# A change to a kernel

A Trainium2 kernel in raw Bass. Each change is traced through the code before it is run; then its result is given, and at the end why.

## The inputs

From the reference program:

~~~python
D_MODEL = 1024
BATCH = 1
SEQ = 1024
DEPTH = 1
DEC_BATCH = 8
DEC_SEQ = 8
PAST_LEN = 8192
PAGE_SIZE = 128
N_MEM = 256
MEM_HEADS = 4
MEM_DH = D_MODEL // MEM_HEADS
RET_HEADS = 4
RET_W = D_MODEL // 2
RET_DV = RET_W // RET_HEADS
RET_DK = RET_DV // 2
RET_QK = RET_HEADS * RET_DK
RET_CHUNK = 128
ROPE_BASE = 10000.0
RWKV_N = 64
RWKV_W = D_MODEL - RET_W
RWKV_HEADS = RWKV_W // RWKV_N
LORA_W = 64
LORA_A = 64
LORA_G = 128
LNX_EPS = 64e-5
N_RET_COLS = 2 * RET_QK + 2 * RET_W
N_RWKV_COLS = 3 * RWKV_W + LORA_W + LORA_A + LORA_G
N_IN_COLS = N_RET_COLS + N_RWKV_COLS
N_GROUPS = 4
EXP_PER_GROUP = 8
N_EXPERTS = N_GROUPS * EXP_PER_GROUP
TOP_K = 2
D_EXPERT = D_MODEL // 2
MOE_BLOCK = 128
EPS = 1e-6
kernel_name = 'hymba_retnet_rwkv7_hmoe_step'
~~~

The reference program's inputs, by name, type and shape:

~~~text
x_prompt: float32 [1, 1024, 1024]
x_sample: float32 [8, 8, 1024]
mem_prompt: float32 [1, 256, 1024]
state_ret: float32 [1, 8, 4, 64, 128]
state_rwkv: float32 [1, 8, 8, 64, 64]
state_shift: float32 [1, 8, 1792]
cache_mem_k: float32 [1, 8, 256, 4, 256]
cache_mem_v: float32 [1, 8, 256, 4, 256]
g_mix: float32 [1, 1024]
w_in: float32 [1, 1024, 3328]
ret_gn: float32 [1, 512]
rwkv_mu: float32 [1, 1792]
rwkv_w0: float32 [1, 512]
rwkv_w2: float32 [1, 64, 512]
rwkv_a0: float32 [1, 512]
rwkv_a2: float32 [1, 64, 512]
rwkv_g2: float32 [1, 128, 512]
rwkv_k_k: float32 [1, 512]
rwkv_k_a: float32 [1, 512]
rwkv_r_k: float32 [1, 8, 64]
rwkv_lnx_w: float32 [1, 512]
rwkv_lnx_b: float32 [1, 512]
w_out: float32 [1, 1024, 1024]
g_mem_q: float32 [1, 1024]
g_mem_kv: float32 [1, 1024]
w_mq: float32 [1, 1024, 1024]
w_mk: float32 [1, 1024, 1024]
w_mv: float32 [1, 1024, 1024]
w_mo: float32 [1, 1024, 1024]
g_ffn: float32 [1, 1024]
w_group_router: float32 [1, 1024, 4]
b_group_router: float32 [1, 4]
w_expert_router: float32 [1, 1024, 32]
b_expert_router: float32 [1, 32]
w_e_gate: float32 [1, 32, 1024, 512]
w_e_up: float32 [1, 32, 1024, 512]
w_e_down: float32 [1, 32, 512, 1024]
g_final: float32 [1024]
~~~

## The kernel

This version passes the check below. Parts that the changes do not touch are left out, as marked.

~~~python
from contextlib import ExitStack
import numpy as np
import concourse.bass as bass
from concourse import mybir
ALU = mybir.AluOpType
ACT = mybir.ActivationFunctionType
AX = mybir.AxisListType
F32 = mybir.dt.float32
I32 = mybir.dt.int32
U32 = mybir.dt.uint32
P = 128
D = 1024
# ... lines 13 to 16 left out
NT = SEQ // P
# ... lines 18 to 21 left out
RH, RDK, RDV = 4, 64, 128
RQK, RW = RH * RDK, RH * RDV
WH, WN = 8, 64
WW = WH * WN
LW, LA, LG = 64, 64, 128
NRET = 2 * RQK + 2 * RW
NRW = 3 * WW + LW + LA + LG
NIN = NRET + NRW
NG, EPG = 4, 8
NE = NG * EPG
DE = 512
# ... lines 33 to 112 left out
def phase_project(core, PS):
    nc, d, sem = core.nc, core.dram, core.sem
    S_ = lambda n: sem("pj_" + n)
# ... lines 116 to 120 left out
    with ExitStack() as ctx:
        sb = lambda n, s, t=F32: ctx.enter_context(nc.sbuf_tensor("pj_" + n, s, t))
# ... lines 123 to 128 left out
        with nc.Block() as block:
            @block.sync
            def _(sp):
# ... lines 132 to 143 left out
                sp.dma_start(d["proj"][0:1, NRET:NIN], d["zero_row"][:]).then_inc(S_("zero_stored"), 16)
# ... lines 145 to 153 left out
            def _(v):
                def split_w(c, par):
                    v.wait_ge(S_("w_high"), c + 1)
                    v.tensor_tensor(w_lo[:, par], w[:, par], as_f32(w_hi[:, par]), ALU.subtract).then_inc(S_("w_split"), 1)
# ... lines 158 to 188 left out
            def _(act):
# ... lines 190 to 194 left out
                def store(c, t):
# ... lines 196 to 198 left out
                    act.copy(out[:, b], PS[:, 4 + b, 0:W]).then_inc(S_("banked"), 1)
                    act.wait_ge(S_("banked"), TILES * c + t + BUFS + 1)
                    act.dma_start(d["proj"][t * P + 1:t * P + 1 + P, bass.ds(c * W, W)], out[:, b]).then_inc(S_(f"stored{b}"), 16)
                def split_w(n, par):
                    act.wait_ge(S_(f"w_loaded{par}"), 16 * n + 16)
                    act.copy(w_hi[:, par], w[:, par]).then_inc(S_("w_high"), 1)
# ... lines 205 to 257 left out
def phase_mixers(core, PS):
    nc, d, sem = core.nc, core.dram, core.sem
    OQ, OV, OG = 0, 2 * RQK, 2 * RQK + RW
    OR = NRET
    OK, OVW, OH = OR + WW, OR + 2 * WW, OR + 3 * WW
    PR, HP, RP = 2, WH // 2, RH // 2
    A_, R_, B_, K_ = range(4)
    IN_CHUNK, RET_MASK, CUM_I, CUM_X = range(4)
    LSC = -0.5 * float(np.exp(-0.5))
    with ExitStack() as ctx:
        sb = lambda n, s, t=F32: ctx.enter_context(nc.sbuf_tensor("mx_" + n, s, t))
        pin, prev = sb("pin", [P, 2, NIN]), sb("prev", [P, NRW])
        rope = sb("rope", [P, 2, 2 * RH, 32])
        mu = sb("mu", [P, NRW])
# ... lines 272 to 274 left out
        wa, g2 = sb("wa", [P, WW]), sb("g2", [LG, WW])
        ident, i64 = sb("ident", [P, P]), sb("i64", [P, WN])
        lev = sb("lev", [P, LEVELS, CH])
        mset = sb("mset", [P, 2, 4, P])
        after = sb("after", [P, P])
        chunk, dbias, cdec, seq = sb("chunk", [P, 2 + DB]), sb("dbias", [P, 2, 5]), sb("cdec", [P, 2, RP]), sb("seq", [P, DB])
# ... lines 281 to 283 left out
        loT, hgT = sb("loT", [P, P]), sb("hgT", [P, P])
        sg = sb("sg", [P, 2, WW])
# ... lines 286 to 292 stand in the diff
        M4 = sb("M4", [P, 2, PR, HP, 2, CH])
        X = sb("X", [P, PR, HP, CH])
# ... lines 295 to 298 left out
        y, yq, tb = sb("y", [P, WW]), sb("yq", [P, WW]), sb("tb", [P, WW])
        o_w, o_r = sb("o_w", [P, WW]), sb("o_r", [P, RW])
        qk, qkt, qkT = sb("qk", [P, 2 * RH, 64]), sb("qkt", [P, 2 * RH, 32]), sb("qkT", [P, 4, P])
        att = sb("att", [P, PR, RP, P])
        S, St = sb("S", [P, RP, RDV]), sb("St", [P, RP, RDV])
        ro, rt = sb("ro", [P, RW]), sb("rt", [P, RW])
        bx = sb("bx", [P, WH, DB, WN])
        Sv = bx[0:WN].rearrange("p h b k -> p (h b k)").rearrange("p (b h k) -> p b h k", b=DB, h=WH)
        Us, Ss = sb("Us", [P, HP, DB, WN]), sb("Ss", [P, RP, DB, RDV])
        dg = pin[:, 1, 0:HP * DB * WN].rearrange("p (m b k) -> p m b k", m=HP, b=DB)
# ... lines 309 to 311 left out
        rows = [slice(0, CH), slice(CH, P)]
        hw = [slice(h * WN, (h + 1) * WN) for h in range(WH)]
        hv = [slice(h * RDV, (h + 1) * RDV) for h in range(RH)]
# ... lines 315 to 318 left out
        K_in = lambda j: pin[:, j % 2, OK:OK + WW]
        R_in = lambda j: pin[:, j % 2, OR:OR + WW]
        V_in = lambda j: pin[:, j % 2, OVW:OVW + WW]
        LAST = [LEVELS - 1, LEVELS_S - 1]
        S_ = lambda n: sem("mx_" + n)
        x_before = lambda i, l, g: 2 * (LEVELS - 1) * i + 2 * (l - 1) + g
        t_before = lambda i, l, g: 2 * LEVELS * i + 2 * l + g
        with nc.Block() as block:
            @block.sync
# ... lines 328 to 334 stand in the diff
                        sp.wait_ge(S_("tb_ready"), j - 1)
                    to = S_(f"loaded{j % 2}")
                    spans = [slice(0, P)] if j < NT else rows
                    for r in spans:
                        n = r.stop - r.start
                        sp.dma_start(pin[r, j % 2], d["proj"][j * P + 1:j * P + 1 + n, :]).then_inc(to, 16)
                        sp.dma_start(prev[r], d["proj"][j * P:j * P + n, OR:NIN]).then_inc(to, 16)
# ... lines 342 to 344 left out
                with nc.allow_non_contiguous_dma(reason="small rows, once"):
                    for dst, src in [(mu[:], wide_row(d["rwkv_mu"][0], NRW)),
                                     *[(V_[x], wide_row(d[x][0] if x != "rwkv_r_k" else d[x][0].rearrange("h n -> (h n)"), 512)) for x in names],
                                     (wa[0:LW], d["rwkv_w2"][0]), (wa[LW:P], d["rwkv_a2"][0]), (g2[:], d["rwkv_g2"][0]),
                                     (ident[:], d["ident"]), (i64[:], d["i64"]), (lev[:], d["lev"]), (mset[:, 0], d["mask_p"]),
                                     (mset[:, 1], d["mask_s"]), (after[:], d["after_s"]), (chunk[:, 0:2], d["chunk_p"]), (chunk[:, 2:], d["chunk_s"]),
# ... lines 351 to 357 left out
                with nc.allow_non_contiguous_dma(reason="states by head"):
                    for m in range(RP):
                        sp.dma_start(Ss[:, m], d["state_ret"][0, :, 2 * m:2 * m + 2].rearrange("b p k e -> (p k) b e")).then_inc(S_("Ss_loaded"), 16)
                sp.dma_start(d["blocks"][NE * P:NBLK * P, :], d["zero_row"][0:1, 0:D].broadcast_to([NOVER * P, D])).then_inc(S_("blocks_cleared"), 16)
                def store_ret(i):
                    sp.wait_ge(S_("o_r_ready"), i + 1)
                    sp.dma_start(d["mixed"][i * P:(i + 1) * P, 0:RW], o_r[:]).then_inc(S_("o_r_stored"), 16)
                def store_rwkv(i):
                    sp.wait_ge(S_("o_w_ready"), i + 1)
                    sp.dma_start(d["mixed"][i * P:(i + 1) * P, RW:D], o_w[:]).then_inc(S_("o_w_stored"), 16)
# ... lines 368 to 373 left out
                for r in rows:
                    sp.dma_start(prev[r.start:r.stop:DS, :], d["state_shift"][0]).then_inc(S_("shift_rows"), 16)
                store_ret(NT - 1)
                store_rwkv(NT - 2)
                sp.dma_start(d["out_shift_p"], d["proj"][SEQ:SEQ + 1, OR:NIN]).then_inc(S_("states_stored"), 16)
                sp.dma_start(d["out_shift_s"], d["proj"][SEQ + 1:SEQ + 1 + NS, OR:NIN].rearrange("(b s) n -> b s n", s=DS)[:, DS - 1, :]).then_inc(S_("states_stored"), 16)
# ... lines 380 to 382 left out
                for m in range(RP):
# ... lines 384 to 392 left out
                sp.wait_ge(S_("states_stored"), 16 * (3 + RP + HP + 1))
# ... lines 394 to 396 left out
            def loads_of(j):
                return 48 * (j // 2 + 1) if j < NT else 48 * (NT // 2) + 96
# ... lines 399 to 414 stand in the diff
                    lk(v.tensor_reduce(stk[:, 0, :], heads(t0[:]), AX.X, ALU.add))
                    v.tensor_scalar(stk[:, 1, :], stk[:, 0, :], 1e-24, 4.0, ALU.max, ALU.mult).then_inc(S_("kk_sum"), 1)
                def key_norm(j):
                    v.wait_ge(S_("kk_rn"), j + 1)
                    v.tensor_tensor(heads(kk[:]), heads(kk[:]), over(stk[:, 2, :], WN), ALU.mult).then_inc(S_("kk_ready"), 1)
                def turned_lora(j):
                    v.wait_ge(S_("loraT"), j + 1)
                    v.tensor_copy(loT[:], PS[:, 5, 0:P])
                    v.tensor_scalar(hgT[:], PS[:, 5, P:2 * P], 0.5, 0.5, ALU.mult, ALU.add).then_inc(S_("loraT_ready"), 1)
                def rates(j):
                    v.wait_ge(S_("rates"), j + 1)
                    v.tensor_tensor(sg[:, 0, :], PS[:, 6, :], V_["rwkv_w0"], ALU.add)
                    v.tensor_tensor(sg[:, 1, :], PS[:, 7, :], V_["rwkv_a0"], ALU.add).then_inc(S_("z_ready"), 1)
                def ret_gate(j):
                    v.wait_ge(S_("rg_tanh"), j + 1)
# ... lines 430 to 436 stand in the diff
                    lk(v.scalar_tensor_tensor(t1[:], sg[:, 1, :], -1.0, V_["rwkv_k_a"], ALU.add, ALU.mult))
                    v.scalar_tensor_tensor(kr[:], t1[:], 1.0, K_in(j), ALU.add, ALU.mult)
# ... lines 439 to 444 stand in the diff
                def operands(j):
                    st = stage[:, j % 2]
# ... lines 447 to 451 left out
                def ret_state(j):
                    v.wait_ge(S_("ret_done"), j + 1)
                    lk(v.tensor_tensor(St[:], S[:], PS[:, 5, 0:RP * RDV].rearrange("p (m e) -> p m e", m=RP), ALU.add))
                    v.tensor_tensor(S[:], St[:], over(cdec[:, 0, :], RDV), ALU.mult).then_inc(S_("S_ready"), 1)
                def ret_sum(j):
                    r = slice(0, P if j < NT else NS)
                    v.wait_ge(S_("ro_copied"), j + 1)
                    lk(v.tensor_reduce(str_[r, 0, :], heads(rt[r], RH), AX.X, ALU.add))
                    v.tensor_scalar(str_[r, 1, :], str_[r, 0, :], 4.0 / RDV, 4.0 * EPS, ALU.mult, ALU.add).then_inc(S_("ret_sum"), 1)
                def ret_out(j):
                    r = slice(0, P if j < NT else NS)
                    v.wait_ge(S_("ret_rn"), j + 1)
                    v.wait_ge(S_("rg_ready"), j + 1)
                    lk(v.tensor_tensor(heads(rt[r], RH), heads(ro[r], RH), over(str_[r, 2, :], RDV), ALU.mult))
                    if j >= 1:
                        v.wait_ge(S_("o_r_stored"), 16 * j)
                    v.tensor_tensor(o_r[r], rt[r], gr[r], ALU.mult).then_inc(S_("o_r_ready"), 1)
# ... lines 469 to 472 left out
                def masked(i, n):
                    v.wait_ge(S_("products"), 4 * i + n + 1)
                    v.tensor_tensor(M4[:, n // 2, n % 2].rearrange("p m x t -> p m (x t)"), PS[:, 4 + n, :].rearrange("p (m t) -> p m t", m=HP),
                                    mset[:, kind(i), IN_CHUNK, :].unsqueeze(1).to_broadcast([P, HP, P]), ALU.mult).then_inc(S_("masked"), 1)
# ... lines 477 to 480 left out
                def level(i, l):
                    for g in range(PR):
                        v.wait_ge(S_("X_done"), x_before(i, l, g) + 1)
                        v.tensor_tensor(X[:, g], PS[:, g, 0:HP * CH].rearrange("p (m t) -> p m t", m=HP),
                                        lev[:, l, :].unsqueeze(1).to_broadcast([P, HP, CH]), ALU.mult).then_inc(S_("X_ready"), 1)
                def state(i, c):
                    n = 2 * i + c
                    v.wait_ge(S_("U_products"), n + 1)
                    lk(v.tensor_tensor(Ut[:], U[:, n % 3], PS[:, c, 0:HP * WN].rearrange("p (m n) -> p m n", m=HP), ALU.add))
                    v.tensor_tensor(U[:, (n + 1) % 3], Ut[:], over(pc[:, i % 2, :, c], WN), ALU.mult).then_inc(S_("U_ready"), 1)
                def y_center(i):
# ... lines 492 to 494 left out
                    v.tensor_tensor(heads(y[:]), heads(y[:]), over(sty[:, 1, :], WN), ALU.subtract).then_inc(S_("y_centered"), 1)
# ... lines 496 to 498 left out
                    v.tensor_scalar(sty[:, 3, :], sty[:, 2, :], 1.0 / WN, LNX_EPS, ALU.mult, ALU.add).then_inc(S_("y_sum"), 1)
                def y_out(i):
# ... lines 501 to 507 stand in the diff
                def pair(i):
                    j = i + 1
                    turn_evict(i)
                    masked(i, 0)
                    masked(i, 1)
# ... lines 513 to 553 stand in the diff
                att_mask(0)
                decay(0)
                bonus_sum(0)
# ... lines 557 to 559 left out
                operands(0)
                ret_state(0)
                for i in range(NT - 1):
# ... lines 563 to 568 stand in the diff
                v.sem_inc(S_("bk"), 1)
                turn_evict(NT)
                masked(NT, 0)
# ... lines 572 to 576 left out
                level(NT, 1)
# ... lines 578 to 581 left out
                for m in range(HP):
                    ins = v.tensor_tensor(dg[:, m], i64[:].unsqueeze(1).to_broadcast([P, DB, WN]), over(pc[:, 0, m, :], WN), ALU.mult)
                    if m == 1:
                        level(NT, 2)
# ... lines 586 to 592 left out
                for m in range(RP):
# ... lines 594 to 600 left out
                ret_sum(NT)
                y_sum(NT)
                ret_out(NT)
                y_out(NT)
            @block.gpsimd
            def _(po):
                def rotary(j):
                    qin = pin[:, j % 2, OQ:OV].rearrange("p (h n) -> p h n", n=64)
# ... lines 609 to 615 left out
                    lk(po.tensor_tensor(qk[:, :, 0:32], qk[:, :, 0:32], qkt[:], ALU.subtract))
# ... lines 617 to 622 left out
                def ret_pow(j):
                    po.wait_ge(S_("ret_sum"), j + 1)
# ... lines 625 to 628 left out
                def ret_gain(j):
                    po.wait_ge(S_("rg_half"), j + 1)
                    po.tensor_tensor(gr[:], gr[:], V_["ret_gn"], ALU.mult).then_inc(S_("rg_ready"), 1)
                def y_terms(i):
                    po.wait_ge(S_("bonus"), i + 1)
# ... lines 634 to 640 stand in the diff
                    po.tensor_tensor(g, g, V_["rwkv_lnx_w"], ALU.mult).then_inc(S_("tb_ready"), 1)
                def spread_values(m):
                    for q in range(PR):
                        po.tensor_tensor(vx[:, q], pin[0:NS, 0, OV:OV + RW][:, hv[2 * m + q]].unsqueeze(1).to_broadcast([NS, DB, RDV]),
# ... lines 645 to 652 left out
                for i in range(NT):
                    rotary(i + 1)
                    ret_pow(i)
# ... lines 656 to 663 stand in the diff
                y_terms(NT)
                po.wait_ge(S_("Ss_products"), 1)
                spread_values(1)
                ret_pow(NT)
                y_pow(NT)
# ... lines 669 to 675 stand in the diff
                def ret_tanh(j):
                    act.wait_ge(S_(f"loaded{j % 2}"), loads_of(j))
                    if j >= 1:
                        act.wait_ge(S_("o_r_ready"), j)
                    act.activation(gr[:], pin[:, j % 2, OG:OG + RW], ACT.Tanh, scale=0.5).then_inc(S_("rg_tanh"), 1)
                def turned_qk(j):
                    act.wait_ge(S_("qkT"), j + 1)
                    act.copy(qkT[:].rearrange("p a t -> p (a t)"), PS[:, 4, :]).then_inc(S_("qkT_ready"), 1)
                def key_square(j):
                    act.wait_ge(S_("kk_raw"), j + 1)
                    act.activation(t0[:], kk[:], ACT.Square).then_inc(S_("kk_squared"), 1)
                def rates(j):
                    act.wait_ge(S_("z_ready"), j + 1)
# ... lines 689 to 697 stand in the diff
                    if j >= 1:
                        act.wait_ge(S_("operands"), j)
                    if j >= 2:
# ... lines 701 to 709 left out
                def ret_copy(j):
# ... lines 711 to 713 left out
                    o = PS[:, 6:8, 0:RP * RDV].rearrange("p q (m e) -> p q m e", m=RP)
                    to = lambda t: t.rearrange("p (m q e) -> p q m e", m=RP, q=PR)
                    act.activation(to(rt[:]), o, ACT.Square)
                    act.copy(to(ro[:]), o).then_inc(S_("ro_copied"), 1)
                def turn_evict(i):
                    for n, t in ((0, A_), (2, R_)):
                        act.wait_ge(S_("turned"), 4 * i + n + 1)
                        act.copy(TQ[:, t].rearrange("p m t -> p (m t)"), PS[:, n, :]).then_inc(S_("TQ_act"), 1)
                def first(i):
                    for g in range(PR):
                        act.wait_ge(S_("D_done"), t_before(i, 0, g) + 1)
                        act.copy(TTT[:, g, 1].rearrange("p m t -> p (m t)"), PS[:, 2 + g, HP * CH:]).then_inc(S_("T_ready"), 1)
                def x0_copy(i):
                    act.wait_ge(S_("x0_done"), i + 1)
                    act.copy(x0[:].rearrange("p q m n -> p (q m n)"), PS[:, 7, :]).then_inc(S_("x0_ready"), 1)
                def level(i, l):
                    n = HP * CH * (1 if l == LAST[kind(i)] else 2)
                    for g in range(PR):
                        act.wait_ge(S_("D_done"), t_before(i, l, g) + 1)
                        act.copy(TTT[:, g].rearrange("p x m t -> p (x m t)")[:, 0:n], PS[:, 2 + g, 0:n]).then_inc(S_("T_ready"), 1)
                def scan(i, c):
                    act.wait_ge(S_("sa_done"), 2 * i + c + 1)
                    act.copy(sas[rows[c]], PS[rows[c], 2:4, 0:HP * WN].rearrange("p q (m n) -> p q m n", m=HP)).then_inc(S_("sas_ready"), 1)
                def y_copy(i):
                    act.wait_ge(S_("y_done"), i + 1)
                    if i >= 1:
                        act.wait_ge(S_("o_w_ready"), i)
                    act.copy(pairs(y[:]), PS[:, 2:4, 0:HP * WN].rearrange("p q (m n) -> p q m n", m=HP)).then_inc(S_("y_copied"), 1)
# ... lines 742 to 744 left out
                def pair(i):
# ... lines 746 to 751 left out
                    level(i, 1)
                    lora_act(j)
# ... lines 754 to 770 stand in the diff
                turned_qk(0)
                key_square(0)
                rates(0)
                gate(0)
                for m in (0, 2):
                    act.wait_ge(S_("Us_turns"), m + 1)
                    act.copy(Us[:, m].rearrange("p b v -> p (b v)"), PS[:, m, :]).then_inc(S_("Us_in_act"), 1)
# ... lines 778 to 785 left out
                act.copy(SV[rows[1]].rearrange("p q m n -> p (q m n)"), pin[rows[1], 0, OVW:OVW + WW]).then_inc(S_("SV_v"), 1)
# ... lines 787 to 789 left out
                act.copy(AUs[:].rearrange("p c m t -> p (c m t)"), PS[:, 4, :]).then_inc(S_("AU_ready"), 1)
                level(NT, 1)
                act.wait_ge(S_("xs_done"), 1)
                act.copy(xs[0:NS].rearrange("p q m n -> p (q m n)"), PS[0:NS, 5, :]).then_inc(S_("xs_ready"), 1)
                level(NT, 2)
                act.wait_ge(S_("oT_done"), 1)
                act.copy(oT.rearrange("p (q n) -> p q n", q=PR), PS[:, 6:8, 0:RP * NS]).then_inc(S_("oT_ready"), 1)
                act.wait_ge(S_("sa_s_done"), 1)
                act.copy(SV[0:NS].rearrange("p q m n -> p (q m n)"), PS[0:NS, 0, :]).then_inc(S_("SV_sa"), 1)
                act.wait_ge(S_("y_done"), NT + 1)
                act.wait_ge(S_("o_w_ready"), NT)
                act.copy(y[0:NS], PS[0:NS, 4, :]).then_inc(S_("y_copied"), 1)
                for m in (0, 2):
                    act.wait_ge(S_("Us_products"), m + 1)
                    act.copy(Us[:, m].rearrange("p b k -> p (b k)"), PS[:, m, :]).then_inc(S_("Us_act"), 1)
# ... lines 805 to 808 left out
                act.copy(ro[0:NS], PS[0:NS, 5, :]).then_inc(S_("ro_copied"), 1)
                act.wait_ge(S_("U_turns"), 1)
                act.wait_ge(S_("y_sum"), NT + 1)
                act.copy(yq[0:WN], PS[0:WN, 4, :]).then_inc(S_("U_turned"), 1)
            @block.tensor
            def _(pe):
                def mm(out, a, b, start=True, stop=True):
                    return pe.matmul(out, a, b, start=start, stop=stop, skip_group_check=True)
                def turn_qk(j):
# ... lines 818 to 820 left out
                    ins.then_inc(S_("qkT"), 1)
# ... lines 822 to 826 left out
                def rates(j):
                    pe.wait_ge(S_("loraT_ready"), j + 1)
                    if j >= 1:
# ... lines 830 to 850 stand in the diff
                    n = DB if k else 2
                    for m in range(HP):
                        ins = mm(PS[:, 5, m * n:(m + 1) * n], sg[:, 0, m * P:(m + 1) * P], cols)
                    ins.then_inc(S_("L_done"), 1)
                def retention(j):
# ... lines 856 to 859 left out
                    for m in range(RP):
                        for q in range(PR):
                            mm(PS[:, 6 + q, m * P:(m + 1) * P], att[:, q, m, :], pin[:, j % 2, OV:OV + RW][:, hv[2 * m + q]], start=m == 0, stop=False)
                    for m in range(RP):
                        for q in range(PR):
                            mm(PS[rows[q], 5, m * RDV:(m + 1) * RDV], qk[:, RH + 2 * m + q, :], pin[:, j % 2, OV:OV + RW][:, hv[2 * m + q]])
                    for m in range(RP):
                        for q in range(PR):
                            ins = mm(PS[:, 6 + q, m * P:(m + 1) * P], qkT[rows[q], m, :], S[rows[q], m, :], start=False)
# ... lines 869 to 909 left out
                def level(i, l):
                    for g in range(PR):
                        pe.wait_ge(S_("T_ready"), t_before(i, l - 1, g) + 1)
                        for m in range(HP):
                            for c in range(2):
                                ins = mm(PS[rows[c], g, m * CH:(m + 1) * CH], M4[rows[c], 0, g, m, 0, :], TTT[rows[c], g, 1, m, :])
                        ins.then_inc(S_("X_done"), 1)
                    for g in range(PR):
                        pe.wait_ge(S_("X_ready"), x_before(i, l, g) + 1)
                        for m in range(HP):
                            for c in range(2):
                                ins = mm(PS[rows[c], 2 + g, m * CH:(m + 1) * CH], X[rows[c], g, m, :], TTT[rows[c], g, 0, m, :], start=False, stop=False)
                            if l < LAST[kind(i)]:
                                for c in range(2):
                                    ins = mm(PS[rows[c], 2 + g, (HP + m) * CH:(HP + m + 1) * CH], TTT[rows[c], g, 0, m, :], X[rows[c], g, m, :], start=False, stop=False)
                        ins.then_inc(S_("D_done"), 1)
                def scan_ready(i):
# ... lines 927 to 939 left out
                    for m in range(HP):
                        for c, q in quads:
                            mm(PS[rows[q], c, m * WN:(m + 1) * WN], stage[rows[c], i % 2, K_, hw[2 * m + q]], V_in(i)[rows[c], hw[2 * m + q]], start=m == 0, stop=False)
                    pe.wait_ge(S_("y0_done"), i + 1)
                def scan_sa(i, c):
# ... lines 945 to 947 left out
                    for m in range(HP):
                        for q in range(PR):
                            ins = mm(PS[rows[c], 2 + q, m * WN:(m + 1) * WN], WT[rows[q], c, m, :], U[rows[q], n % 3, m, :], start=False)
                    ins.then_inc(S_("sa_done"), 1)
                def scan_u(i, c):
                    n = 2 * i + c
                    pe.wait_ge(S_("sas_ready"), n + 1)
                    for m in range(HP):
                        for q in range(PR):
                            ins = mm(PS[rows[q], c, m * WN:(m + 1) * WN], stage[rows[c], i % 2, B_, hw[2 * m + q]], sas[rows[c], q, m, :], start=False)
                    ins.then_inc(S_("U_products"), 1)
                def outputs(i):
                    for m in range(HP):
                        for q, c in quads:
                            ins = mm(PS[rows[c], 2 + q, m * WN:(m + 1) * WN], TQ[rows[q], R_, m, rows[c]], U[rows[q], (2 * i + c) % 3, m, :], start=m == 0, stop=False)
                    ins.then_inc(S_("ru_done"), 1)
                    pe.wait_ge(S_("ru_done"), i + 1)
                    for m in range(HP):
                        for q in range(PR):
                            for c in range(2):
                                mm(PS[rows[c], 2 + q, m * WN:(m + 1) * WN], M4[rows[c], 1, q, m, 1, :], V_in(i)[rows[c], hw[2 * m + q]], start=False, stop=False)
                            for c in range(2):
                                ins = mm(PS[rows[c], 2 + q, m * WN:(m + 1) * WN], M4[rows[c], 0, q, m, 1, :], sas[rows[c], q, m, :], start=False)
                    ins.then_inc(S_("y_done"), 1)
                def pair(i):
# ... lines 973 to 977 left out
                    level(i, 1)
                    turn_qk(j)
                    level(i, 2)
                    turn_lora(j)
# ... lines 982 to 989 stand in the diff
                    scan_u(i, 0)
                    scan_sa(i, 1)
# ... lines 992 to 994 left out
                    outputs(i)
                pe.wait_ge(S_("consts"), 16 * N_CONST)
# ... lines 997 to 1003 stand in the diff
                    for b in range(DB):
                        ins = pe.transpose(PS[:, m, b * WN:(b + 1) * WN], Sv[:, b, 2 * m:2 * m + 2, :].rearrange("p h k -> p (h k)"), ident[0:WN, 0:WN])
# ... lines 1006 to 1011 left out
                r = slice(0, NS)
# ... lines 1013 to 1016 left out
                for m in range(HP):
                    for b in range(DB):
                        for q in range(PR):
                            ins = mm(PS[rows[q], 4, m * P:(m + 1) * P].rearrange("p (x t) -> p x t", x=2)[:, :, b * DS:(b + 1) * DS],
                                     Us[rows[q], m, b, :], TQ[rows[q], 0:2, m, b * DS:(b + 1) * DS])
                ins.then_inc(S_("AU_done"), 1)
                level(NT, 1)
# ... lines 1024 to 1026 left out
                for m in range(HP):
                    mm(PS[r, 5, m * P:(m + 1) * P], AU(m, 0), ident[:], start=m == 0, stop=False)
                for m in range(HP):
                    mm(PS[r, 4, m * P:(m + 1) * P], AU(m, 1), ident[:], start=m == 0, stop=False)
                for m in range(HP):
                    for q in range(PR):
                        ins = mm(PS[r, 5, hw[2 * m + q]], M4[r, 1, q, m, 0, :], V_in(NT)[r, hw[2 * m + q]], start=False)
                ins.then_inc(S_("xs_done"), 1)
                level(NT, 2)
                for m in range(HP):
                    for q in range(PR):
                        mm(PS[r, 4, hw[2 * m + q]], M4[r, 1, q, m, 1, :], V_in(NT)[r, hw[2 * m + q]], start=False, stop=False)
                pe.wait_ge(S_("Ss_loaded"), 32)
                for m in range(RP):
                    for b in range(DB):
                        for q in range(PR):
                            ins = mm(PS[:, 6 + q, m * NS + b * DS:m * NS + (b + 1) * DS], Ss[rows[q], m, b, :], qkT[rows[q], m, b * DS:(b + 1) * DS])
# ... lines 1044 to 1092 left out
def phase_attention(core, PS):
    nc, d, sem = core.nc, core.dram, core.sem
    S_ = lambda n: sem("at_" + n)
# ... lines 1096 to 1099 left out
    with ExitStack() as ctx:
        sb = lambda n, s, t=F32: ctx.enter_context(nc.sbuf_tensor("at_" + n, s, t))
# ... lines 1102 to 1118 left out
        with nc.Block() as block:
# ... lines 1120 to 1234 left out
            def v_max(v, i, n, bank, lk):
                v.wait_ge(S_("scores"), i + 1)
# ... lines 1237 to 1306 left out
            def a_mixT(act, j):
                act.wait_ge(S_("turned0"), j + 1)
                act.copy(aT[:], two(0)).then_inc(S_("mixT"), 1)
# ... lines 1310 to 1315 left out
            def a_pT(act, i):
                act.wait_ge(S_("pT_done"), i + 1)
                act.copy(bT[:], two(0)).then_inc(S_("pT"), 1)
            def a_queries(act, j):
                act.wait_ge(S_("proj1"), j + 1)
                act.copy(hq[:], flat2(4)).then_inc(S_("q_ready"), 1)
                act.wait_ge(S_("turned2"), j + 1)
                act.copy(qT[:], two(4)).then_inc(S_("qT"), 1)
            @block.scalar
            def _(act):
                for j in range(2):
                    for hf in range(2):
                        for m in range(MT):
                            act.wait_ge(S_("mem_projected"), 4 * j + 2 * hf + m + 1)
                            dst = (mk, Vm)[j][:, m, hf * 512:hf * 512 + 512]
                            act.copy(dst, PS[:, 4 + 2 * hf + m, :]).then_inc(S_("k_ready" if j == 0 else "v_ready"), 1)
# ... lines 1332 to 1338 left out
                for b in range(DB):
# ... lines 1340 to 1342 left out
                    act.copy(kcT[:, 1], two(2)).then_inc(S_("kcT1"), 1)
# ... lines 1344 to 1393 left out
            def p_scores(pe, i):
# ... lines 1395 to 1399 left out
                ins.then_inc(S_("scores"), 1)
# ... lines 1401 to 1421 left out
            def p_attention_sample(pe):
# ... lines 1423 to 1444 left out
                ins.then_inc(S_("scores"), 1)
# ... lines 1446 to 1494 left out
def phase_route(core, PS, dest, comb, slot_tok, over_info, raw):
    nc, d, sem = core.nc, core.dram, core.sem
    S_ = lambda n: sem("rt_" + n)
    NR = NG + NE
    NCNT = 2 * NE + NOVER + EPG + 8
    with ExitStack() as ctx:
        sb = lambda n, s, t=F32: ctx.enter_context(nc.sbuf_tensor("rt_" + n, s, t))
# ... lines 1502 to 1508 left out
        M, before = sb("M", [P, TILES, NE]), sb("before", [P, TILES + 1, NE])
# ... lines 1510 to 1517 left out
        with nc.Block() as block:
# ... lines 1519 to 1528 left out
            def _(v):
# ... lines 1530 to 1541 left out
                tt(tg[:], gl, bc(s[:, 0].unsqueeze(2), TILES, NG), ALU.subtract).then_inc(S_("g_shift"), 1)
# ... lines 1543 to 1547 left out
                tt(s[:, 3], s[:, 2], s[:, 1], ALU.subtract).then_inc(S_("e_shift"), 1)
# ... lines 1549 to 1629 left out
def phase_experts(core, PS, slot_tok, over_info, raw):
    nc, d, sem = core.nc, core.dram, core.sem
    S_ = lambda n: sem("ex_" + n)
# ... lines 1633 to 1636 left out
    with ExitStack() as ctx:
        sb = lambda n, s, t=F32: ctx.enter_context(nc.sbuf_tensor("ex_" + n, s, t))
# ... lines 1639 to 1673 left out
        with nc.Block() as block:
# ... lines 1675 to 1722 left out
            def _(pe):
# ... lines 1724 to 1728 left out
                def gate_up_piece(j, par, count):
                    pe.wait_ge(S_("w_split"), count)
                    for k in range(4):
                        c = 4 * (j % 2) + k
                        cols = slice(k * DE, (k + 1) * DE)
# ... lines 1734 to 1736 left out
                def down_piece(j, count):
                    pe.wait_ge(S_("w_split"), count)
                    for k in range(2):
                        c = 2 * (j - 4) + k
                        for hf in range(2):
                            cols = slice(k * D + hf * 512, k * D + hf * 512 + 512)
# ... lines 1743 to 1803 left out
            def _(v):
                def low(j, count):
                    v.wait_ge(S_("w_high"), count)
                    v.tensor_tensor(w_lo[:, j], raw[:, j], as_f32(w_hi[:, j]), ALU.subtract).then_inc(S_("w_split"), 1)
                def rows_low(n, par):
                    v.wait_ge(S_("x_hi"), n + 1)
                    v.tensor_tensor(x_lo[:, par], rows_in(), as_f32(x_hi[:, par]), ALU.subtract).then_inc(S_("x_lo"), 1)
# ... lines 1811 to 1813 left out
                def hidden_low(n):
                    v.wait_ge(S_("h_hi"), n + 1)
                    v.tensor_tensor(h_lo[:], h_in(), as_f32(h_hi[:]), ALU.subtract).then_inc(S_("h_lo"), 1)
# ... lines 1817 to 1857 left out
            def _(act):
                def high(j, loads, used=None, free=None):
# ... lines 1860 to 1862 left out
                    act.copy(w_hi[:, j], raw[:, j]).then_inc(S_("w_high"), 1)
                def rows_high(it, bf):
                    act.wait_ge(S_(f"rows_used{bf}"), it + 1)
                    act.copy(x_hi[:, bf], rows_in()).then_inc(S_("x_hi"), 1)
# ... lines 1867 to 1869 left out
                def hidden_high(n):
                    act.wait_ge(S_("h_turned"), n + 1)
                    act.copy(h_hi[:], h_in()).then_inc(S_("h_hi"), 1)
                def out(n, par, stored):
                    act.wait_ge(S_("w_used"), done_dn(n, 5))
                    act.wait_ge(S_(f"y_stored{par}"), stored)
                    act.copy(y[:, par], rows_out()).then_inc(S_("y"), 1)
# ... lines 1877 to 1913 left out
                def over(j):
                    act.wait_ge(S_("ov_turned"), j + 1)
                    act.copy(xT[:], rows_in()).then_inc(S_("ov_xT"), 1)
# ... lines 1917 to 1919 left out
                    act.copy(y[:, 0], rows_out()).then_inc(S_("ov_y"), 1)
# ... lines 1921 to 1927 left out
    S_ = lambda n: sem("cb_" + n)
    with ExitStack() as ctx:
        sb = lambda n, s, t=F32: ctx.enter_context(nc.sbuf_tensor("cb_" + n, s, t))
# ... lines 1931 to 1933 left out
        rows = [P if t < NT else NS for t in range(TILES)]
# ... lines 1935 to 2000 left out
        core = Core(nc, ctx, dram)
        PS = ctx.enter_context(nc.psum_tensor("banks", [P, 8, 512], F32))
# ... lines 2003 to 2008 left out
        sb = lambda n, s, t: ctx.enter_context(nc.sbuf_tensor("moe_" + n, s, t))
# ... lines 2010 to 2056 left out
~~~

## The check

Each version is built for the chip and then run in the instruction-level simulator with its race detector on. The run must end, and the outputs must be finite and agree with the reference within bounds. A version can fail by a data race, a semaphore race, a deadlock, NaN or inf, wrong values, a read of memory that it has not written, or a refusal by the build. The simulator fills memory that was never written with NaN and refuses most reads of bytes that still belong to an earlier tile.

## Change 1, to the kernel above

~~~diff
--- before.py
+++ after.py
@@ -286,7 +286,7 @@
         ex = sb("ex", [P, 4, WW])
         kk, t0, t1, kr = sb("kk", [P, WW]), sb("t0", [P, WW]), sb("t1", [P, WW]), sb("kr", [P, WW])
         stage = sb("stage", [P, 2, 4, WW])
-        gw, gr = sb("gw", [P, 2, WW]), sb("gr", [P, RW])
+        gw, gr = sb("gw", [P, 3, WW]), sb("gr", [P, RW])
         bonus = sb("bonus", [P, 2, WH])
         stk, sty, str_ = sb("stk", [P, 3, WH]), sb("sty", [P, 5, WH]), sb("str", [P, 3, RH])
         TQ = sb("TQ", [P, 4, HP, P])
@@ -328,7 +328,7 @@
             def _(sp):
                 def load(j):
                     if j >= 1:
-                        sp.wait_ge(S_("shifted"), j)
+                        sp.wait_ge(S_("r_shifted"), j)
                         sp.wait_ge(S_("qk_ready"), j)
                     if j >= 2:
                         sp.wait_ge(S_("y_done"), j - 1)
@@ -399,16 +399,22 @@
             @block.vector
             def _(v):
                 lk = Steps(v, S_("dve_own"))
-                def shift(j):
-                    rw = pin[:, j % 2, OR:NIN]
+                def shift(j, cols, done):
+                    rw, pv, m = pin[:, j % 2, OR:NIN][:, cols], prev[:, cols], mu[:, cols]
                     v.wait_ge(S_(f"loaded{j % 2}"), loads_of(j))
                     if j == NT:
                         v.wait_ge(S_("shift_rows"), 32)
-                    lk(v.tensor_tensor(prev[:], prev[:], rw, ALU.subtract))
-                    lk(v.tensor_tensor(prev[:], prev[:], mu[:], ALU.mult))
-                    v.tensor_tensor(rw, rw, prev[:], ALU.add).then_inc(S_("shifted"), 1)
+                    lk(v.tensor_tensor(pv, pv, rw, ALU.subtract))
+                    lk(v.tensor_tensor(pv, pv, m, ALU.mult))
+                    v.tensor_tensor(rw, rw, pv, ALU.add).then_inc(S_(done), 1)
+                def shift_v(j):
+                    shift(j, slice(2 * WW, NRW), "v_shifted")
+                def shift_k(j):
+                    shift(j, slice(WW, 2 * WW), "k_shifted")
+                def shift_r(j):
+                    shift(j, slice(0, WW), "r_shifted")
                 def keys(j):
-                    v.wait_ge(S_("shifted"), j + 1)
+                    v.wait_ge(S_("k_shifted"), j + 1)
                     v.tensor_tensor(kk[:], K_in(j), V_["rwkv_k_k"], ALU.mult).then_inc(S_("kk_raw"), 1)
                 def key_sum(j):
                     v.wait_ge(S_("kk_squared"), j + 1)
@@ -430,7 +436,7 @@
                     v.scalar_tensor_tensor(gr[:], gr[:], 1.0, pin[:, j % 2, OG:OG + RW], ALU.add, ALU.mult).then_inc(S_("rg_half"), 1)
                 def att_mask(j):
                     v.wait_ge(S_("att_done"), j + 1)
-                    v.tensor_tensor(att[:], PS[:, 5:7, 0:RP * P].rearrange("p q (m t) -> p q m t", m=RP),
+                    v.tensor_tensor(att[:], PS[:, 4:6, 0:RP * P].rearrange("p q (m t) -> p q m t", m=RP),
                                     mset[:, kind(j), RET_MASK, :].unsqueeze(1).unsqueeze(1).to_broadcast([P, PR, RP, P]), ALU.mult).then_inc(S_("att_ready"), 1)
                 def decay(j):
                     v.wait_ge(S_("z_tanh"), j + 1)
@@ -439,6 +445,7 @@
                     v.wait_ge(S_("kk_ready"), j + 1)
                     lk(v.scalar_tensor_tensor(t0[:], sg[:, 1, :], 1.0, kk[:], ALU.add, ALU.mult))
                 def bonus_sum(j):
+                    v.wait_ge(S_("r_shifted"), j + 1)
                     lk(v.tensor_tensor(t1[:], R_in(j), kr[:], ALU.mult))
                     lk(v.tensor_tensor(t1[:], t1[:], V_["rwkv_r_k"], ALU.mult))
                     v.tensor_reduce(bonus[:, j % 2, :], heads(t1[:]), AX.X, ALU.add).then_inc(S_("bonus"), 1)
@@ -501,7 +508,7 @@
                     v.wait_ge(S_("y_rn"), i + 1)
                     lk(v.tensor_tensor(heads(y[:]), heads(y[:]), over(sty[:, 4, :], WN), ALU.mult))
                     v.wait_ge(S_("tb_ready"), i + 1)
-                    lk(v.tensor_tensor(y[:], y[:], gw[:, i % 2, :], ALU.mult))
+                    lk(v.tensor_tensor(y[:], y[:], gw[:, i % 3, :], ALU.mult))
                     if i >= 1:
                         v.wait_ge(S_("o_w_stored"), 16 * i)
                     v.tensor_tensor(o_w[:], y[:], tb[:], ALU.add).then_inc(S_("o_w_ready"), 1)
@@ -513,41 +520,45 @@
                     first(i)
                     masked(i, 2)
                     masked(i, 3)
-                    ret_sum(i)
                     if i >= 1:
                         y_center(i - 1)
-                    shift(j)
                     level(i, 1)
-                    ret_out(i)
+                    shift_v(j)
+                    level(i, 2)
+                    shift_k(j)
                     keys(j)
-                    level(i, 2)
+                    level(i, 3)
+                    ret_sum(i)
+                    turned_lora(j)
+                    key_sum(j)
+                    level(i, 4)
+                    rates(j)
                     if i >= 1:
                         y_sum(i - 1)
-                    turned_lora(j)
-                    key_sum(j)
-                    level(i, 3)
-                    rates(j)
+                    shift_r(j)
+                    level(i, 5)
+                    key_norm(j)
+                    ret_out(i)
+                    att_mask(j)
+                    decay(j)
+                    state(i, 0)
                     if i >= 1:
                         y_out(i - 1)
-                    ret_gate(j)
-                    level(i, 4)
-                    key_norm(j)
-                    att_mask(j)
-                    level(i, 5)
-                    decay(j)
-                    bonus_sum(j)
-                    state(i, 0)
                     operands(j)
                     state(i, 1)
+                    bonus_sum(j)
+                    ret_gate(j)
                 v.memset(U[:, 0], 0.0)
                 v.memset(S[:], 0.0).then_inc(S_("init"), 1)
                 v.wait_ge(S_("consts"), 16 * N_CONST)
                 v.tensor_scalar(V_["rwkv_k_a"], V_["rwkv_k_a"], 0.5, None, ALU.mult).then_inc(S_("init"), 1)
                 v.wait_ge(S_("init"), 2)
-                shift(0)
+                shift_v(0)
+                shift_k(0)
                 keys(0)
                 turned_lora(0)
                 key_sum(0)
+                shift_r(0)
                 rates(0)
                 ret_gate(0)
                 key_norm(0)
@@ -563,6 +574,7 @@
                     pair(i)
                     ret_state(i + 1)
                 pair(NT - 1)
+                v.wait_ge(S_("bonus"), NT + 1)
                 v.tensor_tensor(bk[rows[0]], t0[rows[0]], ex[rows[0], 3], ALU.mult)
                 lk(v.tensor_tensor(bk[rows[1]], kr[rows[1]], ex[rows[1], 3], ALU.mult))
                 lk(v.tensor_tensor(kS[0:NS].rearrange("p a b -> p (a b)").rearrange("p (h k) -> p h k", h=RH), qk[0:NS, RH:2 * RH, :], over(kdec[0:NS], RDK), ALU.mult))
@@ -634,7 +646,7 @@
                     po.wait_ge(S_("gate_copied"), i + 1)
                     if i >= 1:
                         po.wait_ge(S_("o_w_ready"), i)
-                    g = gw[:, i % 2, :]
+                    g = gw[:, i % 3, :]
                     lk(po.tensor_tensor(heads(tb[:]), heads(V_in(i)), over(bonus[:, i % 2, :], WN), ALU.mult))
                     lk(po.tensor_tensor(tb[:], tb[:], V_["rwkv_lnx_b"], ALU.add))
                     lk(po.tensor_tensor(tb[:], tb[:], g, ALU.mult))
@@ -656,8 +668,8 @@
                     key_pow(i + 1)
                     if i >= 1:
                         y_pow(i - 1)
+                    y_terms(i)
                     ret_gain(i + 1)
-                    y_terms(i)
                 po.wait_ge(S_("y_done"), NT)
                 spread_values(0)
                 y_pow(NT - 1)
@@ -669,7 +681,7 @@
             @block.scalar
             def _(act):
                 def lora_act(j):
-                    act.wait_ge(S_("shifted"), j + 1)
+                    act.wait_ge(S_("v_shifted"), j + 1)
                     act.activation(lora[:, 0:64], pin[:, j % 2, OH:OH + 64], ACT.Tanh)
                     act.copy(lora[:, 64:128], pin[:, j % 2, OH + 64:OH + 128])
                     act.activation(lora[:, 128:256], pin[:, j % 2, OH + 128:OH + 256], ACT.Tanh, scale=0.5).then_inc(S_("lora_act"), 1)
@@ -689,9 +701,9 @@
                     act.activation(sg[:], sg[:], ACT.Tanh, scale=0.5).then_inc(S_("z_tanh"), 1)
                 def gate(j):
                     act.wait_ge(S_("g_done"), j + 1)
-                    if j >= 2:
-                        act.wait_ge(S_("o_w_ready"), j - 1)
-                    act.copy(gw[:, j % 2, :], PS[:, 4, :]).then_inc(S_("gate_copied"), 1)
+                    if j >= 3:
+                        act.wait_ge(S_("o_w_ready"), j - 2)
+                    act.copy(gw[:, j % 3, :], PS[:, 6, :]).then_inc(S_("gate_copied"), 1)
                 def decays(j):
                     k = kind(j)
                     act.wait_ge(S_("L_done"), j + 1)
@@ -754,17 +766,17 @@
                     turned_qk(j)
                     level(i, 2)
                     key_square(j)
-                    ret_tanh(j)
                     level(i, 3)
+                    level(i, 4)
                     rates(j)
-                    level(i, 4)
+                    level(i, 5)
                     gate(j)
-                    level(i, 5)
                     act.wait_ge(S_("W_done"), i + 1)
                     act.copy(WT[:], PS[:, 0:2, 0:HP * CH].rearrange("p c (m t) -> p c m t", m=HP)).then_inc(S_("W_ready"), 1)
                     scan(i, 0)
                     decays(j)
                     scan(i, 1)
+                    ret_tanh(j)
                 act.wait_ge(S_("consts"), 16 * N_CONST)
                 lora_act(0)
                 ret_tanh(0)
@@ -830,21 +842,23 @@
                         pe.wait_ge(S_("x0_ready"), j)
                     mm(PS[:, 6, :], loT[0:LW, :], wa[0:LW, :])
                     mm(PS[:, 7, :], loT[LW:P, :], wa[LW:P, :]).then_inc(S_("rates"), 1)
-                def gate_att(j):
+                def gate(j):
+                    pe.wait_ge(S_("z_ready"), j + 1)
+                    mm(PS[:, 6, :], hgT[:], g2[:]).then_inc(S_("g_done"), 1)
+                def scores(j):
                     pe.wait_ge(S_("qkT_ready"), j + 1)
-                    mm(PS[:, 4, :], hgT[:], g2[:]).then_inc(S_("g_done"), 1)
-                    pe.wait_ge(S_("z_ready"), j + 1)
+                    pe.wait_ge(S_("loraT_ready"), j + 1)
                     for m in range(RP):
                         for q in range(PR):
-                            ins = mm(PS[:, 5 + q, m * P:(m + 1) * P], qkT[rows[q], RP + m, :], qkT[rows[q], m, :])
+                            ins = mm(PS[:, 4 + q, m * P:(m + 1) * P], qkT[rows[q], RP + m, :], qkT[rows[q], m, :])
                     ins.then_inc(S_("att_done"), 1)
                 def decays(j):
                     k = kind(j)
                     pe.wait_ge(S_("z_tanh"), j + 1)
-                    pe.wait_ge(S_("gate_copied"), j + 1)
-                    mm(PS[:, 4, :], mset[:, k, CUM_X, :], sg[:, 0, :])
                     mm(PS[:, 7, :], mset[:, k, CUM_I, :], sg[:, 0, :])
                     pe.wait_ge(S_("att_ready"), j + 1)
+                    mm(PS[:, 4, :], mset[:, k, CUM_X, :], sg[:, 0, :])
+                    pe.wait_ge(S_("gate_copied"), j + 1)
                     if k:
                         mm(PS[:, 6, :], after[:], sg[:, 0, :])
                     cols = chunk[:, 2:] if k else chunk[:, 0:2]
@@ -982,8 +996,9 @@
                     level(i, 3)
                     rates(j)
                     level(i, 4)
-                    gate_att(j)
+                    scores(j)
                     level(i, 5)
+                    gate(j)
                     scan_ready(i)
                     scan_sa(i, 0)
                     decays(j)
@@ -997,7 +1012,8 @@
                 turn_qk(0)
                 turn_lora(0)
                 rates(0)
-                gate_att(0)
+                scores(0)
+                gate(0)
                 decays(0)
                 pe.wait_ge(S_("Sv_loaded"), 16)
                 for m in range(HP):
~~~

### Trace

1. The hunks, in order:
   - `gw` becomes `[P, 3, WW]`, +2048 bytes per partition.
   - `load` waits on `r_shifted` instead of `shifted`.
   - `shift` splits into column ranges with `v_shifted`, `k_shifted`, `r_shifted`; `keys` waits on `k_shifted`.
   - `att_mask` reads banks 4:6, not 5:7.
   - `bonus_sum` waits on `r_shifted`.
   - `y_out` uses `gw[i % 3]`.
   - The DVE `pair` and prologue are reordered; the tail waits for `bonus`.
   - On Pool, `y_terms` uses `% 3` and precedes `ret_gain`.
   - ACT: `lora_act` waits on `v_shifted`; `gate` reads bank 6 into `gw[j % 3]`; `rates`, `gate`, `ret_tanh` move later.
   - PE: `gate_att` splits into `gate` (bank 6) and `scores` (banks 4, 5); the `decays` waits are reordered.

2. Do the slices cover the old range? NRW = 1536 + 256 = 1792. The slices are 0:512 (R), 512:1024 (K) and 1024:1792 (V and lora), which meet exactly. `lora_act` reads from OH = OR+1536, inside the V slice. `K_in` starts at OR+512, inside the K slice. Every element of pin and prev is still shifted once.

3. Can `load(j)` overwrite `prev` early? `shift_r(j-1)` is the last of the three on DVE. That queue is strict FIFO, and `lk` inside `shift_r` waits for completions behind the two earlier slices. `r_shifted >= j` therefore covers all readers of `prev`. For pin[j%2], `y_done >= j-1` and `tb_ready >= j-1` together cover block j-2. The late `ret_gate(j-2)` ends pair(j-3), before the `masked(j-2, n)` increments that feed `y_done` of j-2. Closed by `sp.wait_ge(S_("y_done"), j - 1)`.

4. R read after write on DVE: `bonus_sum(j)` used to precede `operands(j)` and now follows it. The Trainium skill's page on the vector engine says DRAIN does not make a same-engine read-after-write safe. Is the R shift complete before `operands`, whose body is left out? After `shift_r(j)`, `ret_out(i)` runs `lk(v.tensor_tensor(heads(rt[r], RH)...` and `decay` runs `lk(...)`; each waits for a later instruction on the FIFO engine. The R columns have landed by then. In the prologue, `bonus_sum(0)` still waits explicitly.

5. Banks 4 and 5 in `scores(j)`: bank 4 last held the qk transposes, which ACT reads; `qkT_ready` covers it. Bank 5 held the lora transposes, which DVE reads; `loraT_ready` covers it. Scores use q = 0, 1, hence banks 4 and 5, matching `PS[:, 4:6...]`.

6. Bank 6: `rates` writes 6 and 7, and DVE reads both before `z_ready`. `gate` waits `z_ready >= j+1`, then overwrites 6. `hgT` comes from `turned_lora(j)`, ahead of `rates(j)` on DVE, so it is also ready. ACT copies 6 and raises `gate_copied`.

7. `decays(j)` on PE: bank 7 is written after `z_tanh`, which follows `z_ready`. Bank 4 now comes after `att_ready`, needed because att sits there. Bank 5 (the L columns) also follows `att_ready`. Bank 6 for k follows `gate_copied`. Does retention rewrite 6 while ACT copies it? PE passes the `gate_copied` wait in `decays` first; other waits of retention are left out. No bank is entered with a printed reader still open.

8. `gw` slots: `gate(j)` with j = 3 waits `o_w_ready >= 1`, so `y_out(0)` has released slot 0. At j = 8, slot 2 needs `y_out(5)`, count 6 = j-2. `y_terms(i)` and `y_out(i)` both use i % 3. In the tail `y_out(7)` reads slot 1 and `gate(8)` writes slot 2, so they are disjoint. At ACT pair(i), `y_out(i-2)` already ran in DVE pair(i-1), so no cycle arises.

9. Deadlock walk of pair(i), j = i+1:
   - DVE level 1, then `shift_v`; ACT level 1, then `lora_act`; PE level 2, then `turn_lora`.
   - DVE `shift_k` and `keys` after level 2 feed ACT `key_square` before ACT level 3.
   - DVE `turned_lora` after level 3 feeds PE `rates` after its level 3.
   - DVE `rates` after level 4 feeds ACT `rates`, which precedes ACT level 5. DVE level 5 needs only PE X products, which need T of level 4, already copied.
   - PE `gate` needs `z_ready`, already issued. ACT `gate` follows level 5.
   - PE `decays` needs `att_ready`; DVE `att_mask` comes before `state(i, 0)`, so PE reaches `scan_u(i, 0)`.

10. Pool: `ret_pow(i)` needs `ret_sum` (after level 3), `key_pow(j)` needs `kk_sum`, and `y_pow(i-1)` needs `y_sum` (before level 5). `key_norm` and `ret_out` come later on DVE. Then `y_terms(i)` needs `o_w_ready >= i`, given by `y_out(i-1)` in the same pair. `ret_gain(j)` needs `ret_gate(j)` at the pair's end. With the old Pool order, `ret_gain` would have stalled `y_terms` behind the late gate; the swap avoids that. `ret_out(i)` needs `rg_ready >= i+1` from Pool iteration i-1. No cycle there.

11. `bonus[:, j % 2]`: `bonus_sum(j)` follows `y_out(j-2)`, which waits `tb_ready >= j-1`, so `y_terms(j-2)` has finished reading that slot. `kr` is read by `bonus_sum(j)` after `operands(j)`; its next writer is `decay(j+1)`. `gr`: `ret_tanh(j)` waits `o_r_ready >= j`, and `ret_out(i)` now precedes it in the pair. `t1` has DVE users in order with `lk`; the tail adds `v.wait_ge(S_("bonus"), NT + 1)` before `bk`.

12. sp: `load(1)` now waits for `shift_r(0)`, after `key_sum(0)`. That needs only `kk_squared` and `loraT` of block 0, fed by block 0 and constants. The exact order of sp lines 351 to 373 is left out. `store_ret(i)` and `store_rwkv(i-1)` depend only on pair(i), so moving their producers inside the pair adds no cross-pair dependency.

13. Space: gw grows by 2 KiB. Several tensors are left out, so no total can be formed. Aliases in lines 309 to 311 and any unseen wait on `shifted` cannot be judged either; every printed one was renamed.

14. The riskiest new access is bank 4, shared by att and the CUM_X product; `pe.wait_ge(S_("att_ready"), j + 1)`, now ahead of that matmul, closes it. Next is the `gw` rotation, closed by `o_w_ready >= j - 2`. No printed line yields a fault, so a pass is the expected result, with residual risk in space and in left-out lines.

Verdict before the run: it passes the check (chance of passing: 82 in 100).

### Result

The version passed the check. It also gave the right result on a Trainium2 chip.

## Why change 1 passed

A near version failed with a data race:

~~~text
RaceCondition: Single-core race (core 0)
WRITE(mx_t1) without proper synchronization with prior op READ(mx_t1) which is DVE instruction #589, but this WRITE is only synchronized with DVE instructions through #588.
Prior Instruction I-3001 : DVE TensorReduce wait:S[mx_dve_own]>=182 out=[dt.float32@mx_bonus_set:[[16, 128], [1, 8]]] in=[dt.float32@mx_t1_set:[[512, 128], [64, 8], [1, 64]]] op=AluOpType.add axis=AxisListType.X  update:S[mx_bonus]++1
Current Instruction I-3004 : DVE TensorTensor out=[dt.float32@mx_t1_set:[[512, 64], [1, 512]]] in=[dt.float32@mx_t0_set:[[512, 64], [1, 512]], dt.float32@mx_ex_set+1536:[[2048, 64], [1, 512]]] op=AluOpType.mult 
~~~

From that version to this one:

~~~diff
--- before.py
+++ after.py
@@ -575,4 +575,5 @@
                     ret_state(i + 1)
                 pair(NT - 1)
+                v.wait_ge(S_("bonus"), NT + 1)
                 v.tensor_tensor(bk[rows[0]], t0[rows[0]], ex[rows[0], 3], ALU.mult)
                 lk(v.tensor_tensor(bk[rows[1]], kr[rows[1]], ex[rows[1], 3], ALU.mult))
~~~

The easiest break is the end of `pair(NT - 1)`. The change moves `bonus_sum(j)` behind `state(i, 1)`, leaving only `ret_gate(j)` before the tail. The last reader of `t1` is `v.tensor_reduce(bonus[:, j % 2, :], heads(t1[:]), ...)`, which is not wrapped in `lk`. The tail's first write, `v.tensor_tensor(bk[rows[0]], t0[rows[0]], ex[rows[0], 3], ALU.mult)`, lands in `mx_t1`. That alias is not in the printed code, but the message shows it.

In the near version nothing on the DVE waits for that reduce before the tail's first write. I-3004 writes `mx_t1` while synchronized only through DVE #588, and the read, I-3001, is #589. The one differing line, `v.wait_ge(S_("bonus"), NT + 1)`, needs 9 increments. `bonus_sum` for blocks 0 to 8 gives exactly 9, the ninth from I-3001.

Before the change, `state(i, 0)` and `state(i, 1)` stood between the reduce and the tail. Each holds an `lk` step issued after the reduce on the DVE, which covered it.

The deciding rule comes from the message: a DVE write needs completion synchronization with an earlier DVE read of the same bytes. The Trainium skill's vector engine page measures only the read-after-write case as unsafe.

The trace in hindsight. The forecast was right. Step 11 holds the deciding line, the added `bonus` wait "before `bk`", but gives no reason for it. Its words "t1 has DVE users in order with `lk`" are false for the last reader: the `tensor_reduce` in `bonus_sum` has no `lk`, only `.then_inc(S_("bonus"), 1)`. Step 14 calls bank 4 "the riskiest new access"; the near version's run places a proven danger at `t1`.

The slice bounds, the `gw` count of 6 at j = 8 and the `bonus` slot argument recount correctly. Steps 7, 12 and 13 rested partly on left-out lines: retention's waits, the sp order, the aliases and the space total. The pass settles the space doubt and the doubt about a leftover wait on `shifted` for the build and simulator; the chip result was also right.

To carry over. When a block moves to the end of a DVE sequence, find its last read that has no `lk` and the next write of those bytes, aliases included. Check that a wait covering that read still stands between them.
